# A change to a kernel

A Trainium2 kernel in raw Bass. Each change is traced through the code before it is run; then its result is given, and at the end why.

## The inputs

From the reference program:

~~~python
D_MODEL = 2048
BATCH = 1
SEQ = 256
DEPTH = 1
D_MIX = D_MODEL
D_RWKV = D_MIX // 2
RWKV_HEAD = 64
RWKV_HEADS = D_RWKV // RWKV_HEAD
D_POOL = D_MIX - D_RWKV
POOL_WINDOWS = (2, 4, 8, 16)
N_POOL_GROUPS = len(POOL_WINDOWS)
POOL_GROUP = D_POOL // N_POOL_GROUPS
DECAY_LORA = max(32, int(round(1.8 * D_RWKV ** 0.5 / 32)) * 32)
AAA_LORA = max(32, int(round(1.8 * D_RWKV ** 0.5 / 32)) * 32)
GATE_LORA = max(32, int(round(0.6 * D_RWKV ** 0.8 / 32)) * 32)
RWKV_SPLITS = (D_RWKV, 2 * D_RWKV, 3 * D_RWKV, 3 * D_RWKV + DECAY_LORA, 3 * D_RWKV + DECAY_LORA + AAA_LORA)
N_RWKV_COLS = 3 * D_RWKV + DECAY_LORA + AAA_LORA + GATE_LORA
D_IN = N_RWKV_COLS + D_POOL
D_FF = ((8 * D_MODEL // 3 + 255) // 256) * 256
CONV_WIDTH = 3
N_MOD = 6
RMS_EPS = 1e-6
GN_EPS = 64e-5
L2_EPS = 1e-12
D_CONV = D_MODEL // 2
N_HEADS = 16
N_KV_HEADS = 4
HEAD_DIM = 64
D_ATTN = N_HEADS * HEAD_DIM
D_KV = N_KV_HEADS * HEAD_DIM
WINDOW = 128
BLOCK = 128
ROPE_THETA = 10000.0
EPS = 1e-6
def setup_inputs(seed=0):
    out = dict(first_inputs(seed))
    for name, value in second_inputs(seed + 1).items():
        if name != "x":
            out[name + "_2"] = value
    return out
def setup_inputs(seed=0):
    import zlib
    import numpy as np
    out = dict(_drawn_inputs(seed))
    spreads = {}
    factors = {'a0': 3.887,
     'ln_x_w': 3.633,
     'ln_x_b': 8.0,
     'pool_b': 8.0,
     'conv_b': 7.147,
     'norm_mix_g_2': 2.962,
     'b_gate_2': 8.0,
     'sink_logits_2': 64.0,
     'norm_ffn_g_2': 14.03,
     'ffn_conv_b_2': 13.757,
     'norm_final_g_2': 7.875}
    for name, (base, spread) in spreads.items():
        noise = np.random.default_rng([zlib.crc32(name.encode()), seed]).standard_normal(out[name].shape)
        drawn = base * np.exp(spread * noise) if base else spread * noise
        out[name] = jnp.asarray(drawn.astype(out[name].dtype))
    for name, factor in factors.items():
        out[name] = (out[name] * factor).astype(out[name].dtype)
    return out
~~~

## The kernel

This version passes the check below. Parts that the changes do not touch are left out, as marked.

~~~python
from contextlib import ExitStack
import concourse.bass as bass
from concourse import mybir
ALU = mybir.AluOpType
ACT = mybir.ActivationFunctionType
AX = mybir.AxisListType
F32 = mybir.dt.float32
F32R = mybir.dt.float32r
P = 128
T = 256
DM = 2048
KT = DM // P
HEAD = 64
# ... lines 14 to 20 left out
CH = 64
# ... lines 22 to 24 left out
DKT = 15
# ... lines 26 to 92 left out
C_RES = {"ident": 0, "ones": 128, "headones": 256, "eps": 384, "rms_eps": 384, "gn_eps": 385}
# ... lines 94 to 103 left out
def quarters(s, n, part):
    if s == SEGMENTS - 1:
        return [2 * n + part] if n < SEG_HALVES else []
    first = n + n // 2
    return [first] if part == 0 else [first + 1] if n % 2 else []
# ... lines 109 to 132 left out
def blocks_program(nc, stream, x_in, param_in, lora_in, pool_w_in, pool_inv_in, res_in, wkv_in, att_in, out):
    with ExitStack() as ctx:
# ... lines 135 to 161 left out
        def layout(at=0):
# ... lines 163 to 189 left out
        zmat = rec("zmat", [P, 8, CH])
# ... lines 191 to 195 left out
        state = rec("state", [P, 2, 2, HEAD])
        faded = wssq[:, 0:2 * HEAD].rearrange("p (a n) -> p a n", a=2)
# ... lines 198 to 200 left out
        t2 = rec("t2", [P, 2, T])
# ... lines 202 to 228 left out
        row_norm, twice_norm, key_cols, group_cols = small[:, 26:28], small[:, 28:30], small[:, 0:8], small[:, 8:16]
        head_pair = res[:, 256:384].rearrange("p (h d) -> p h d", h=2)[:, :, 0]
        ident = res[:, 0:128]
# ... lines 232 to 240 left out
        bank = [ctx.enter_context(nc.psum_tensor(f"bank{n}", [P, 512], F32)) for n in range(4)]
        banks4 = ctx.enter_context(nc.psum_tensor("banks4", [P, 4, 512], F32))
        bank += [banks4[:, n] for n in range(4)]
        aux, ada = bank[2], bank[3]
        rstd, rstd_twice = aux[:, T:2 * T], ada[:, T:2 * T]
# ... lines 246 to 262 left out
        kk_cols, kk_wide, kk_scaled = sem("kk_cols"), sem("kk_wide"), sem("kk_scaled")
        gn_cols, gn_wide = sem("gn_cols"), sem("gn_wide")
# ... lines 265 to 272 left out
        inverse_ready = sem("inverse_ready")
        from_state, from_state_out, r_mm, r_ready, u_mm, u_ready = sem("from_state"), sem("from_state_out"), sem("r_mm"), sem("r_ready"), sem("u_mm"), sem("u_ready")
        s_mm, s_ready, y_mm, y_ready = sem("s_mm"), sem("s_ready"), sem("y_mm"), sem("y_ready")
        var_in, var_sum, gn_std, gn_out, mixed = (
            sem("var_in"), sem("var_sum"), sem("gn_std"), sem("gn_out"), sem("mixed"))
        pool_z, pool_mm, pool_out = sem("pool_z"), sem("pool_mm"), sem("pool_out")
        rot_mm, roped, vt_mm, vt_ready = sem("rot_mm"), sem("roped"), sem("vt_mm"), sem("vt_ready")
        score_mm, masked, shifted, expd, divided = sem("score_mm"), sem("masked"), sem("shifted"), sem("expd"), sem("divided")
        av_mm, av_ready = sem("av_mm"), sem("av_ready")
        kk_half, kk_raw, normed_y, convolved = sem("kk_half"), sem("kk_raw"), sem("normed_y"), sem("convolved")
        yahi_ready, ya_ready, merged, small_out = sem("yahi_ready"), sem("ya_ready"), sem("merged"), sem("small_out")
        pt_mm, pt_ready, o_mm, oahi_ready, oa_ready = sem("pt_mm"), sem("pt_ready"), sem("o_mm"), sem("oahi_ready"), sem("oa_ready")
        def tile_bank(t):
            if isinstance(t, tuple):
                return bank[((0, 1, 3, 7) if t[0] == "wout" else (4, 5, 6, 7))[t[1]]][:, :]
            for phase in ("up1", "up2"):
                n = t - FIRST_TILE[phase]
                if 0 <= n < TILES[phase]:
                    return bank[(0, 1, 4, 5)[n % 4]][:, :]
            n = t - FIRST_TILE["wout"]
            if 0 <= n < TILES["wout"]:
                return bank[(0, 1, 3, 7)[n % 4]][:, :]
            n = t - FIRST_TILE["ao"]
            if 0 <= n < TILES["ao"] and n % 4 < 2:
                return bank[(3, 7)[n % 4]][:, :]
            return bank[t % 2][:, :]
        def large_half(t):
            return tile_bank(t)[:, 0:T]
        def small_half(t):
            return tile_bank(t)[:, T:2 * T]
        def pcol(name, n, count=1):
            return par[:, bass.ds(PCOL[name] + n, count)] if not isinstance(n, int) else par[:, PCOL[name] + n:PCOL[name] + n + count]
        def one(t, n):
            if isinstance(n, int):
                return t[:, n]
            return t[:, bass.ds(n, 1)].rearrange("p o n -> p (o n)")
        def col(t, n):
            return t[:, n:n + 1] if isinstance(n, int) else t[:, bass.ds(n, 1)]
        def flat(t):
            return t.rearrange("p a b -> p (a b)")
        def half(e):
# ... lines 314 to 319 stand in the diff
            return t[:, n:n + 2] if isinstance(n, int) else t[:, bass.ds(n, 2)]
        FILLS = ["h1", "mixed", "h2", "u1", "gmix", "u2"]
        SUMS = ["x0", "x1", "x2", "x4", "x5"]
        READ_BEFORE = {"h1": 0, "mixed": 2 * (FIRST_CHUNK["wout"]), "h2": 2 * FIRST_CHUNK["up1"]}
        def make_chain(eng, counter):
            now = {"n": 0, "i": 0, "per": 0, "due": 0}
            def link(ins):
                now["n"] += 1
                ins.then_inc(counter, 1)
                eng.wait_ge(counter, now["n"] + now["per"] * now["i"])
            def enter(i, start, per):
                now["due"] = now["n"] + per
                now["n"] -= per * start
                now["i"], now["per"] = i, per
            def leave(start, times):
                per = now["per"]
                now["n"] += per * start
                assert now["n"] == now["due"], f"{now['n'] - now['due']} links more in the loop's body than said"
                now["n"] += per * (times - 1)
                now["i"], now["per"] = 0, 0
            return link, enter, leave
        block = ctx.enter_context(nc.Block())
        @block.sync
        def _(sp):
            sp.dma_start(par[:], param_in).then_inc(par_loaded, 16)
            sp.dma_start(res[:], res_in).then_inc(res_loaded, 16)
            def load(r):
                static, i, per = r
                dst = raw[:, static % RING].rearrange("p k n -> p (k n)")
                if isinstance(i, int):
                    src = stream[source(static + per * i)]
                else:
                    src = stream[bass.ds(per * i + source(static), 1)].rearrange("o p n -> p (o n)")
                sp.dma_start(dst, src).then_inc(raw_full[static % RING], 16)
            def load_four(phase):
                for n in range(4):
                    r = PLACE[FIRST_CHUNK[phase]] + n
                    freed(r - RING)
                    first, kt = RAW[0] if phase == "lora" else source(r - n), FOUR_ORDER[phase][4 * n]
                    src = stream[first:first + 4, :, kt * P:(kt + 4) * P].rearrange("j p n -> p j n")
                    dst = raw[:, r % RING].rearrange("p (j k) n -> p j (k n)", j=4)
# ... lines 361 to 399 left out
        def _(pe):
# ... lines 401 to 404 left out
            def blocks_product(k, t, blocks, pair, starts, stops, ready=None):
                for n, (b, kt) in enumerate(blocks):
# ... lines 407 to 410 left out
                    nc.tensor.matmul(tile_bank(t), wh, flat(pair[:, kt]), start=starts and n == 0, stop=False)
# ... lines 412 to 441 left out
            def ada_chunk(r, n):
# ... lines 443 to 447 left out
                for g in range(4):
                    mm = nc.tensor.matmul(ada[32 * g:32 * g + 32, :], crep[:, kt], src[:, 512 * g:512 * g + 512],
                                          start=kt == 0, stop=kt == KT - 1, tile_position=(0, 32 * g))
                mm.then_inc(ada_used, 1)
            def ada_turn(n):
                pe.wait_ge(ada_copied, n + 1)
                for b in range(4):
                    mm = nc.tensor.transpose(aux[:, b * P:(b + 1) * P], ada_row[:, b * P:(b + 1) * P], ident)
                mm.then_inc(ada_turned, 1)
            def stat(name):
# ... lines 458 to 470 left out
                token_sums(aux, ((ssq, one_col), (ft[:, 1], one_col))).then_inc(stat_ready, 1)
            def spread(dst, cols, signal):
                for b in range(2):
                    mm = nc.tensor.transpose(dst[:, b * P:(b + 1) * P], cols[:, b:b + 1].to_broadcast([P, P]), ident)
# ... lines 475 to 495 left out
            def lora_decay(j):
                if j >= 2:
                    pe.wait_ge(lora_out, 4 * (j - 2) + 4)
                for p in range(2):
                    for c in range(2):
                        d = (2 * j + p) * P + 64 * c
                        for w in range(2):
                            mm = nc.tensor.matmul(work[2 * (j % 2) + w][half(c), p * T:(p + 1) * T], lora_w[half(w), 0, d:d + 64],
                                                  lora_x[half(w), 0], start=True, stop=True, tile_position=(64 * w, 64 * c))
# ... lines 505 to 514 left out
            def hold(signal, value):
                pe.wait_ge(signal, value)
                pe.sem_inc(pe_held, 1)
            def products_step(g):
                hold(prep_done, g + 1)
                for j in range(4):
                    p, hh = j // 2, j % 2
                    for w in range(2):
                        for q in range(2):
                            rows, m = half(q), 4 * q + j
                            for e in range(2):
                                c = 2 * hh + e
                                dst = work[m // 2][half(e), (m % 2) * 256 + w * 128:(m % 2) * 256 + w * 128 + 128]
                                mm = nc.tensor.matmul(dst, bk[rows, p, w, c * CH:(c + 1) * CH],
                                                      ar[rows, p, c].rearrange("p a t -> p (a t)"), start=True, stop=True,
                                                      tile_position=(64 * q, 64 * e))
                            if hh == 1 and w == 1:
                                mm.then_inc(products, 1)
            def turn_step(g):
                pe.wait_ge(products_masked, 4 * g + 4)
                hold(token_shifted, LORA_CHUNKS + 6 + 6 * g)
                for n in range(12):
                    ph, w = n // 3, n % 3
                    p, hh = ph // 2, ph % 2
                    cols = slice(hh * P, hh * P + P)
                    dst = work[n // 4][:, (n % 4) * P:(n % 4 + 1) * P]
                    if w == 2:
                        mm = nc.tensor.matmul(dst, vraw[:, p, cols], centring[:], start=True, stop=True)
                    else:
                        mm = nc.tensor.transpose(dst, bk[:, p, w, cols], ident)
                    if n % 4 == 3:
                        mm.then_inc(turned, 1)
            def pairs(level, order):
                for ks in order:
                    for j in range(2):
                        for k in ks:
                            for e in range(2):
                                yield 2 * k + j, k, e, half_of(k, level, e)
# ... lines 553 to 555 left out
            def z_step(g, level):
                hold(level_ready, 6 * g + level + 1)
                if level == 0:
                    for m in range(8):
                        for e in range(2):
                            mm = nc.tensor.matmul(work[3][half(e), m * CH:(m + 1) * CH], bm[half(e), 0, m], eye[half(e), :],
                                                  start=True, stop=True, tile_position=(64 * e, 64 * e))
                else:
                    hold(level_done, 5 * g + level)
                    if level == 1:
                        hold(tok_ready, 3 * g + 3)
                    for m, k, e, t in pairs(level, PAIRS[level % 2]):
                        dst, cols = level_tile(k, level, m % 2)
                        mm = nc.tensor.matmul(dst[half(t), cols], bm[half(e), level % 2, m], tinvt[half(e), m], start=True,
                                              stop=True, tile_position=(64 * e, 64 * t))
                mm.then_inc(level_z, 1)
            def t_step(g, level):
                hold(level_zs, 5 * g + level)
                if level > 1:
                    hold(inverse_ready, 10 * g + 2 * level - 2)
                if level < 5:
                    for m, k, e, t in pairs(level, PAIRS[level % 2]):
                        dst, cols = level_tile(k, level, m % 2)
                        mm = nc.tensor.matmul(dst[half(e), cols], tinv[half(t), m], zmat[half(t), m], start=True,
                                              stop=True, tile_position=(64 * t, 64 * e))
                    mm.then_inc(level_t, 1)
                for m, k, e, t in pairs(level, ((0, 1), (3, 2))):
                    new = half_of(k, level + 1, e)
                    at = 128 * (k // 2) + CH * (m % 2)
                    mm = nc.tensor.matmul(work[2 if t == new else 3][half(new), at:at + CH], zmat[half(t), m], tinv[half(t), m],
                                          start=True, stop=True, tile_position=(64 * t, 64 * new))
                mm.then_inc(level_t, 1)
            def rows_of(c):
                hh, e = c // 2, c % 2
                return 64 * e, [(4 * q + 2 * p + hh, p, q, 2 * p + hh) for p in range(2) for q in range(2)]
            def av_step(g):
                hold(level_zs, 5 * g + 5)
                for hh in range(2):
                    for q in range(2):
                        for e in range(2):
                            for p in range(2):
                                at = (2 * hh + q) * CH
                                to = half_of(p, 0, e)
                                mm = nc.tensor.matmul(work[e][half(to), at:at + CH], nb[half(e), 4 * q + 2 * p + hh, 2],
                                                      tok[half(e), 2 * p + hh, 2, half(q)], start=True, stop=True,
                                                      tile_position=(64 * e, 64 * to))
                mm.then_inc(av_mm, 1)
            def r_step(g, c):
                hold(s_ready, 3 * g + c)
                for m, p, q, ph in rows_of(c)[1]:
                    to = half_of(p, 0, c % 2)
                    mm = nc.tensor.matmul(work[q][half(to), 256:256 + CH], ar[half(q), p, c, 0], state[half(q), c % 2, p],
                                          start=True, stop=True, tile_position=(64 * q, 64 * to))
                mm.then_inc(r_mm, 1)
                for p in range(2):
                    for q in range(2):
                        at = 2 * CH * c + p * CH
                        mm = nc.tensor.matmul(work[2][half(q), at:at + CH], state[half(q), c % 2, p], ar[half(q), p, c, 1],
                                              start=True, stop=True, tile_position=(64 * q, 64 * q))
                mm.then_inc(from_state, 1)
            def u_step(g, c):
                e = c % 2
                if c == 0:
                    hold(inverse_ready, 10 * g + 10)
                    hold(av_ready, g + 1)
                else:
                    hold(r_ready, 3 * g + c)
                for q in range(2):
                    for p in range(2):
                        at = half_of(p, 0, e)
                        src = av[half(at), 0, 0, q] if c == 0 else rs[half(at), e, q]
# ... lines 627 to 636 stand in the diff
                        cols = slice(64 * q, 64 * q + 64)
# ... lines 638 to 648 stand in the diff
                        for m, _, q, ph in heads[2 * p:2 * p + 2]:
                            rows = slice(64 * q, 64 * q + 64)
                            dst = work[3][rows, p * T + c * CH:p * T + (c + 1) * CH]
                            lhs = tok[e:e + 64, ph, 2, rows] if values is None else values[e:e + 64, 2 * p + q]
# ... lines 653 to 658 stand in the diff
            def head_columns(src):
# ... lines 660 to 671 stand in the diff
                if g == NGROUP - 1:
                    pe.wait_ge(mod_ready, 6)
                else:
                    pe.wait_ge(kk_scaled, g + 2)
# ... lines 676 to 685 stand in the diff
                head_columns(flat(t2[:])).then_inc(kk_sum, 1)
            def bonus_step(i):
                pe.wait_ge(bonus_in, i + 1)
                if i:
                    pe.wait_ge(gn_out, i)
                head_sum(t1).then_inc(bonus_sum, 1)
            def recurrence_step(n, g):
                first = {0: (products_step, ()), 1: (z_step, (0,)), 2: (t_step, (1,)), 3: (t_step, (2,)),
                         4: (t_step, (3,)), 5: (t_step, (4,)), 6: (t_step, (5,)), 7: (u_step, (0,)),
                         8: (r_step, (1,)), 10: (u_step, (2,)), 11: (r_step, (3,)), 13: (var_step, ())}
                then = {1: (z_step, (1,)), 2: (z_step, (2,)), 3: (z_step, (3,)), 4: (z_step, (4,)),
                        5: (z_step, (5,)), 6: (av_step, ()), 8: (u_step, (1,)), 9: (r_step, (2,)), 11: (u_step, (3,))}
                (first if g == NGROUP - 1 else then)[14] = (var_spread, ())
                states = {(7, 1): 0, (9, 0): 1, (10, 1): 2}
                for part, steps in ((0, first), (1, then)):
                    if (n, part) == (1, 0):
                        turn_step(g)
                    if n in steps:
                        step, more = steps[n]
# ... lines 705 to 713 stand in the diff
                k = 2 * FIRST_CHUNK["wkv"] + h
                t = FIRST_TILE["wkv"] + h // 2
                if h % 2 == 0 and q % 2 == 0:
                    tile_wait(t, 0, 0)
                if q % 2 == 0:
                    pe.wait_ge(lo_ready, k + 1)
                blocks = [(b, 8 * (h % 2) + b) for b in range(4 * (q % 2), 4 * (q % 2) + 4)]
                mm = blocks_product(k, t, blocks, act2, q % 4 == 0, q % 4 == 3)
                if q % 2 == 1:
                    mm.then_inc(half_used, 1)
            def opening():
                ada_chunk(ADA_PLACE[0], ADA0)
                for n in range(OPEN_FIRST, 16):
                    full_half("wkv", n, 0, 0, free=n < OPEN_FIRST + 4)
                    for j in LORA_AT.get(n, ()):
                        if j == 0:
                            pe.wait_ge(lora_loaded, 16)
                            pe.wait_ge(lora_act, 1)
                            pe.wait_ge(tile_sum, 4)
                        lora_decay(j)
                    if n == 6:
                        pe.wait_ge(lora_act, 3)
                    if 6 <= n <= 9:
                        lora_gate(n - 6)
                    for a in (1, 2) if n == OPEN_FIRST else (n,):
                        ada_chunk(ADA_PLACE[a], ADA0 + a)
                    if n == 6:
                        kk_step(0)
                    if n == 8:
                        kk_spread(0)
                    if n == 14:
                        bonus_step(0)
            def pool_step(j):
                pe.wait_ge(pool_z, j + 1)
                if j == 0:
                    pe.wait_ge(pool_loaded, 32)
                if j == 3:
                    pe.wait_ge(pool_out, 2)
                for d in range(2):
                    for k in range(2):
                        mm = nc.tensor.matmul(work[j % 3][:, d * T:(d + 1) * T], pool_w[:, j, k, d], mix[:, NR + 2 * j + k],
                                              start=k == 0, stop=k == 1)
                mm.then_inc(pool_mm, 1)
            def segment(s):
                last = s == SEGMENTS - 1
                for n in range(16):
                    steps = recurrence_step(n, s - 1)
                    for part in range(2):
                        for q in quarters(s, n, part):
                            quarter(s, q)
                        if part == 1 and n % 2 == 0 and not last:
                            for a in (n, n + 1):
                                ada_chunk(ADA_PLACE[KT * s + a], ADA0 + KT * s + a)
                        next(steps)
                        if n == 10 and part == 0 and not last:
# ... lines 769 to 822 left out
            for s in range(2):
                for p in range(2):
                    mm = nc.tensor.transpose(work[1][:, s * 256 + p * P:s * 256 + (p + 1) * P],
                                             qkv[:, 10 + p, s * P:(s + 1) * P], ident)
            mm.then_inc(vt_mm, 1)
            branches(1)
            def attend(n, i, kv):
# ... lines 830 to 833 left out
                if n == 1:
# ... lines 835 to 839 left out
                    for b in range(2):
                        for c in range(2):
                            for e in range(2):
                                at = b * P + 64 * c
                                mm = nc.tensor.matmul(work[1 + e][half(c), b * T:(b + 1) * T], qr[half(e), at:at + 64],
                                                      qkv[half(e), 8 + kv], start=True, stop=True, tile_position=(64 * e, 64 * c))
                                if b == 1 and c == 1:
                                    mm.then_inc(score_mm, 1)
                if n == 4:
                    pe.wait_ge(divided, j + 1)
                    for e in range(2):
                        for b in range(2):
                            for s in range(2):
                                mm = nc.tensor.transpose(work[1 + e][:, s * T + b * P:s * T + (b + 1) * P],
                                                         prob[:, e, b, s * P:(s + 1) * P], ident)
# ... lines 855 to 893 left out
        def _(act):
# ... lines 895 to 907 left out
            def std(name):
                act.wait_ge(stat_ready, SUMS.index(name) + 1)
                nc.scalar.activation(row_norm, aux[:, 0:2], ACT.Sqrt, bias=rms_eps, scale=1.0 / DM).then_inc(std_ready, 1)
# ... lines 911 to 936 left out
            nc.scalar.activation(crep[:], par[:, 0:KT].unsqueeze(2).to_broadcast([P, KT, 32]), ACT.Silu).then_inc(crep_ready, 1)
# ... lines 938 to 1000 left out
            def keys_out(g):
                act.wait_ge(av_mm, g + 1)
                nc.scalar.activation(av[:].rearrange("p e h q t -> p e (h q t)"), banks4[:, 0:2, 0:256], ACT.Copy).then_inc(av_ready, 1)
            def state_part(g, c):
                act.wait_ge(from_state, 3 * g + c)
                act.wait_ge(mixed, g)
                nc.scalar.activation(t2[:, :, c * CH:(c + 1) * CH], work[2][:, 2 * CH * c:2 * CH * (c + 1)].rearrange("p (a t) -> p a t", a=2),
                                     ACT.Copy).then_inc(from_state_out, 1)
            def variance_in(g):
                act.wait_ge(y_ready, g + 1)
                nc.scalar.activation(flat(zmat[:]), flat(t2[:]), ACT.Square).then_inc(var_in, 1)
            def group_std(g):
                act.wait_ge(var_sum, g + 1)
                nc.scalar.activation(group_cols, aux[:, 0:8], ACT.Sqrt, bias=gn_eps, scale=1.0 / HEAD).then_inc(gn_std, 1)
            def group_affine(g):
                act.wait_ge(gn_out, 1 + g)
                for p in range(2):
                    nc.scalar.activation(t2[:, p], t2[:, p], ACT.Identity, scale=pcol("ln_w", p + 2 * g), bias=pcol("ln_b", p + 2 * g))\
                        .then_inc(normed_y, 1)
            def decay_out(i):
                act.wait_ge(cumulated, i + 1)
                nc.scalar.activation(flat(ep[:]), flat(en[:]), ACT.Exp, scale=-EXP_HALF).then_inc(decays, 1)
                nc.scalar.activation(flat(ea[:]), flat(ea[:]), ACT.Exp, scale=-EXP_HALF).then_inc(decays, 1)
                act.wait_ge(decays, 2 + 3 * i)
                nc.scalar.activation(flat(en[:]), flat(en[:]), ACT.Exp, scale=EXP_HALF).then_inc(decays, 1)
            def square_keys(i):
                act.wait_ge(kk_raw, i + 1)
                nc.scalar.activation(flat(t2[:]), flat(kk), ACT.Square).then_inc(kk_sq, 1)
            def key_norm(i):
                act.wait_ge(kk_sum, i + 1)
                nc.scalar.activation(key_cols, aux[:, 0:8], ACT.Sqrt).then_inc(kk_norm, 1)
# ... lines 1032 to 1046 left out
            def segment(s):
                g, last = s - 1, s == SEGMENTS - 1
                for n in range(0 if s else OPEN_FIRST, 17):
# ... lines 1050 to 1071 left out
                    if last and n == 1:
                        act.dma_start(pool_w[:].rearrange("p g a b n -> p (g a b n)"), pool_w_in).then_inc(pool_loaded, 16)
                        act.dma_start(flat(pool_inv[:]), pool_inv_in).then_inc(pool_loaded, 16)
# ... lines 1075 to 1212 left out
            nc.scalar.activation(flat(vtok[:]), work[1][:, :], ACT.Copy).then_inc(vt_ready, 1)
            branches(1)
            def attend(n, i, kv):
# ... lines 1216 to 1224 left out
                if n == 4:
                    for e in range(2):
# ... lines 1227 to 1230 left out
                        nc.scalar.activation(flat(pt[:, 2 * e:2 * e + 2]), work[1 + e][:, :], ACT.Copy).then_inc(pt_ready, 1)
# ... lines 1232 to 1271 left out
        def _(dve):
# ... lines 1273 to 1295 left out
            def reciprocal_std(name):
                dve.wait_ge(std_ready, SUMS.index(name) + 1)
                nc.vector.reciprocal(row_norm, row_norm).then_inc(rows_ready, 1)
# ... lines 1299 to 1341 left out
            nc.vector.scalar_tensor_tensor(out=centring[:], in0=headones, scalar=-1.0 / HEAD, in1=ident, op0=ALU.mult, op1=ALU.add)\
                .then_inc(derived, 1)
            dve.wait_ge(derived, 4)
            def mod_columns(n):
                dve.wait_ge(ada_turned, n + 1)
                src = aux[:, :].rearrange("p (b g r) -> p g b r", b=4, g=4)[:, :, :, 0]
# ... lines 1348 to 1354 left out
            mod_columns(0)
            mod_columns(1)
            norm_scale(0, 1, "norm1_g")
            reciprocal_std("x0")
            spread_done("x0")
            cut_lo(0)
            cut_lo(1)
            fill_lo("h1", lambda n: col(gs[:, 0], n), 0, phase="lora")
            def token_shift(dst, t, mu):
                nc.vector.scalar_tensor_tensor(out=dst[:, 1:T], in0=joined[:, t % 2, 0:T - 1], scalar=mu, in1=dst[:, 1:T],
                                               op0=ALU.mult, op1=ALU.add).then_inc(token_shifted, 1)
            def join_first(j):
                if j >= 2:
                    dve.wait_ge(token_shifted, j - 1)
                join(joined[:, j % 2], "lora", j, four=True)
            def lora_shifted(j):
                dve.wait_ge(scaled, j + 1)
                token_shift(lora_x[:, j], j, pcol("mu", j))
            join_first(0)
            join_first(1)
            lora_shifted(0)
            join_first(2)
            lora_shifted(1)
            join_first(3)
            lora_shifted(2)
            def preparation(n, i):
                late = 1 if i else 0
                if n == 1:
                    if i == 0:
                        dve.wait_ge(lora_out, 4)
                        dve.wait_ge(wkv_loaded, 16)
                        link(nc.vector.tensor_copy(eye_pair.rearrange("p (m t) -> p m t", m=2), eye.unsqueeze(1).to_broadcast([P, 2, CH])))
                    for p in range(2):
                        ins = nc.vector.tensor_tensor_scan(en[:, p], scanmask, one(mix, p + 2 * i), 0.0, ALU.mult, ALU.add)
                        link(ins)
                    nc.vector.tensor_tensor(ea[:], en[:], kept(mix, 2 * i), ALU.subtract).then_inc(cumulated, 1)
                if n == 4 + 2 * late:
                    dve.wait_ge(token_shifted, LORA_CHUNKS + 2 + 6 * i)
                    nc.vector.tensor_scalar(kk[:, 0], kraw[:, 0], pcol("k_k", 2 * i), None, ALU.mult).then_inc(kk_half, 1)
                    dve.wait_ge(kk_half, i + 1)
                    nc.vector.tensor_scalar(kk[:, 1], kraw[:, 1], pcol("k_k", 2 * i + 1), None, ALU.mult).then_inc(kk_raw, 1)
# ... lines 1396 to 1402 stand in the diff
                    for p in range(2):
                        link(nc.vector.tensor_scalar(t1[:, p], one(aa, p + 2 * i), pcol("k_a", p + 2 * i), col(om_ka, p + 2 * i),
                                                     ALU.mult, ALU.add))
                    link(nc.vector.tensor_tensor(t1, t1, kraw[:], ALU.mult))
                if n == 9 + late:
                    dve.wait_ge(kk_wide, i + 1)
                    nc.vector.tensor_tensor(kk, kk, aux[:, :].rearrange("p (a t) -> p a t", a=2), ALU.mult).then_inc(kk_scaled, 1)
                    dve.wait_ge(kk_scaled, i + 1)
                    dve.wait_ge(decays, 3 * i + 3)
                    link(nc.vector.tensor_tensor(bk[:, :, 1], t1, en[:], ALU.mult))
                    link(nc.vector.tensor_tensor(bk[:, :, 0], kk, kept(aa, 2 * i), ALU.mult))
                    link(nc.vector.tensor_tensor(bk[:, :, 0], bk[:, :, 0], en[:], ALU.mult))
                if n == 10 + late:
                    link(nc.vector.scalar_tensor_tensor(out=t1[:, 0], in0=rraw[:, 0], scalar=pcol("r_k", 2 * i), in1=t1[:, 0],
                                                        op0=ALU.mult, op1=ALU.mult))
                    nc.vector.scalar_tensor_tensor(out=t1[:, 1], in0=rraw[:, 1], scalar=pcol("r_k", 2 * i + 1), in1=t1[:, 1],
                                                   op0=ALU.mult, op1=ALU.mult).then_inc(bonus_in, 1)
                if n == 14:
                    chunks = "p a (c t) -> p (a c) t"
                    arv = ar[:].rearrange("p a c w t -> p (a c) w t")
                    link(nc.vector.tensor_tensor(arv[:, :, 1], rraw[:].rearrange(chunks, c=4), ep[:].rearrange(chunks, c=4), ALU.mult))
                    link(nc.vector.scalar_tensor_tensor(out=arv[:, :, 0], in0=kk.rearrange(chunks, c=4), scalar=-1.0,
                                                        in1=ea[:].rearrange(chunks, c=4), op0=ALU.mult, op1=ALU.mult))
                    nc.vector.tensor_copy(dc[:].rearrange("p a c -> p (a c)"), ep[:].rearrange(chunks, c=4)[:, :, CH - 1])\
                        .then_inc(prep_done, 1)
            def bonus_value(i):
                dve.wait_ge(bonus_sum, i + 1)
                dve.wait_ge(token_shifted, LORA_CHUNKS + 6 + 6 * i)
                nc.vector.tensor_tensor(bv, aux[:, :].rearrange("p (a t) -> p a t", a=2), vraw[:], ALU.mult).then_inc(bonus_added, 1)
            def masked_products(g):
                for done, b in enumerate((0, 2, 1, 3)):
                    dve.wait_ge(products, 4 * g + done + 1)
                    nc.vector.tensor_tensor(nb[:, 2 * b:2 * b + 2].rearrange("p m (v w) t -> p (m v) (w t)", v=2),
                                            work[b][:, :].rearrange("p (m x) -> p m x", m=4),
                                            prodmask.unsqueeze(1).to_broadcast([P, 4, 128]), ALU.mult).then_inc(products_masked, 1)
            eyes = eye.unsqueeze(1).to_broadcast([P, 8, CH])
            eye_pairs = eye_pair.unsqueeze(1).unsqueeze(1).to_broadcast([P, 2, 2, 2 * CH])
            def mats(b):
                return b[:, :].rearrange("p (m t) -> p m t", m=8)
            def level_start(g):
                dve.wait_ge(level_ready, 6 * g + 1)
                link(nc.vector.tensor_tensor(tinv[:, 0:4], bm[:, 0, 0:4], eyes[:, 0:4], ALU.add))
                for e in range(2):
                    link(nc.vector.tensor_tensor(tinv[half(1 - e), 4:8], bm[half(e), 0, 4:8], eyes[half(e), 4:8], ALU.add))
                dve.wait_ge(level_z, 6 * g + 1)
                nc.vector.tensor_tensor(tinvt[:], mats(work[3]), eyes, ALU.add).then_inc(level_done, 1)
            def level_copy(g, level):
                dve.wait_ge(level_z, 6 * g + level + 1)
                nc.vector.tensor_tensor(four_pairs(zmat), level_out(level), eye_pairs, ALU.add).then_inc(level_zs, 1)
            def r_out(g, c):
                dve.wait_ge(r_mm, 3 * g + c)
                nc.vector.tensor_tensor(rs[:, c % 2], banks4[:, 0:2, 256:256 + CH], av[:, c % 2, c // 2], ALU.add).then_inc(r_ready, 1)
            def u_out(g, c):
                rows = half(c % 2)
                dve.wait_ge(u_mm, 4 * g + c + 1)
                nc.vector.tensor_copy(us[rows].rearrange("p (a q) t -> p a (q t)", a=2), banks4[rows, 0:2, 0:2 * CH])\
                    .then_inc(u_ready, 1)
            def s_out(g, c):
                dve.wait_ge(s_mm, 3 * g + c + 1)
                for p in range(2):
                    fresh, fade = work[2][:, p * HEAD:(p + 1) * HEAD], dc[:, p, c:c + 1]
                    new = state[:, (c + 1) % 2, p]
                    if c == 0:
                        ins = nc.vector.tensor_scalar(new, fresh, fade, None, ALU.mult)
                    else:
                        ins = nc.vector.scalar_tensor_tensor(out=new, in0=fresh, scalar=fade, in1=faded[:, p], op0=ALU.mult,
                                                             op1=ALU.add)
                ins.then_inc(s_ready, 1)
            def fade(g, c):
                dve.wait_ge(s_ready, 3 * g + c)
                for p in range(2):
                    ins = nc.vector.tensor_scalar(faded[:, p], state[:, c % 2, p], dc[:, p, c:c + 1], None, ALU.mult)
                link(ins)
            def y_out(g):
                dve.wait_ge(y_mm, 4 * g + 4)
                outputs = work[3][:, :].rearrange("p (a t) -> p a t", a=2)
                link(nc.vector.tensor_copy(t2[:, :, 0:CH], outputs[:, :, 0:CH]))
                dve.wait_ge(from_state_out, 3 * g + 3)
# ... lines 1481 to 1487 stand in the diff
            def finish_group(g):
                dve.wait_ge(normed_y, 2 * g + 2)
                link(nc.vector.tensor_tensor(t2[:], t2[:], bv, ALU.add))
                nc.vector.tensor_tensor(kept(mix, 2 * g), t2[:], kept(g_sb, 2 * g), ALU.mult).then_inc(mixed, 1)
            def recurrence(n, g):
                if n == 0:
                    masked_products(g)
                if n == 1:
                    level_start(g)
                    level_copy(g, 1)
                if 2 <= n <= 5:
                    level_copy(g, n)
                if n == 7:
                    u_out(g, 0)
                    s_out(g, 0)
                    fade(g, 1)
                if n == 8:
                    u_out(g, 1)
                if n == 9:
                    s_out(g, 1)
                    fade(g, 2)
                    r_out(g, 2)
                if n == 10:
                    u_out(g, 2)
                    s_out(g, 2)
                if n == 11:
                    u_out(g, 3)
                if n == 12:
                    y_out(g)
                if n == 13:
                    normalise(g)
                if n == (14 if g == NGROUP - 1 else 15):
                    scale_group(g)
                if n == (14 if g == NGROUP - 1 else 16):
                    finish_group(g)
            def joined_tile(s, m):
                t = FIRST_TILE["wkv"] + wkv_tile(s, m)
                pooled = m - 6 if s == 0 else m + 2
                kept_whole = s == SEGMENTS - 1 or m >= 6
                dve.wait_ge(half_used, 2 * FIRST_CHUNK["wkv"] + 2 * wkv_tile(s, m) + 2)
                halves = tile_bank(t).rearrange("p (h t) -> p t h", h=2)
# ... lines 1529 to 1536 left out
            def segment(s):
                last = s == SEGMENTS - 1
                for n in range(0 if s else OPEN_FIRST, 17):
# ... lines 1540 to 1555 left out
                    if s == 0 and 6 <= n <= 9:
                        j = n - 6
                        dve.wait_ge(lora_mm, 5 + j)
                        link(nc.vector.tensor_copy(flat(g_sb[:, 2 * j:2 * j + 2]), work[j][:, :]))
# ... lines 1560 to 1733 left out
            nc.vector.reciprocal(twice_norm, twice_norm).then_inc(twice_rows, 1)
# ... lines 1735 to 1786 left out
            def attend(n, i, kv):
# ... lines 1788 to 1794 left out
                if n == 1:
                    for e in range(2):
# ... lines 1797 to 1799 left out
                        nc.vector.scalar_tensor_tensor(out=flat(prob[:, e]), in0=work[1 + e][:, :], scalar=HEAD ** -0.5, in1=band,
# ... lines 1801 to 1803 left out
                    sink = pcol("sink", 8 * kv + 2 * i, 2).unsqueeze(2).to_broadcast([P, 2, 2])
# ... lines 1805 to 1808 left out
                if n == 3:
                    dve.wait_ge(expd, 5 * j + 5)
                    link(nc.vector.tensor_tensor(small[:, 12:16], small[:, 12:16], small[:, 8:12], ALU.add))
                    link(nc.vector.reciprocal(small[:, 12:16], small[:, 12:16]))
# ... lines 1813 to 1839 left out
            with dve.Fori(0, 4) as i:
                enter(i, 0, 8)
                for n in range(8):
# ... lines 1843 to 1845 left out
                    part = (n // 2) % 2
                    dve.wait_ge(small_out, n + 1 + 8 * i)
                    nc.vector.tensor_tensor(yb[:, 2 * part + n % 2], large_half(t), prob[:, part, n % 2], ALU.add)\
                        .then_inc(tile_sum, 1)
                    dve.wait_ge(tile_sum, t + 1 + 8 * i)
                    link(nc.vector.tensor_tensor(yb[:, 2 * part + n % 2], yb[:, 2 * part + n % 2], one(gates[:, :, n % 2], ct),
                                                 ALU.mult))
                    if n % 2 == 1:
                        nc.vector.tensor_tensor(ft[:, part], yb[:, 2 * part], yb[:, 2 * part + 1], ALU.add).then_inc(merged, 1)
                        dve.wait_ge(ahi_ready, 16 * FILLS.index("gmix") + n // 2 + 1 + 4 * i)
                        nc.vector.tensor_tensor(one(gated2[:, :, 1], ct), ft[:, part], one(gated2[:, :, 0], ct).bitcast(F32), ALU.subtract)\
# ... lines 1857 to 1872 left out
            for q in range(4):
                nc.vector.tensor_tensor(x[:, 4 * q:4 * q + 4], x[:, 4 * q:4 * q + 4],
                                        rstd.unsqueeze(1).to_broadcast([P, 4, T]), ALU.mult).then_inc(xnew, 1)
        @block.gpsimd
        def _(pool):
# ... lines 1878 to 1898 left out
            def levels(g):
                pool.wait_ge(products_masked, 4 * g + 4)
                for level in range(6):
# ... lines 1902 to 1904 left out
                    mask = cw[:, 256 + CH * level:256 + CH * (level + 1)].unsqueeze(1).to_broadcast([P, 8, CH])
# ... lines 1906 to 1912 left out
            for j in range(NPOOL):
# ... lines 1914 to 1922 left out
                link(nc.gpsimd.tensor_tensor(dst[:, :, 16:16 + T], src[:, :, 16:16 + T],
                                             pool_inv[:, j].unsqueeze(1).to_broadcast([P, 2, T]), ALU.mult))
# ... lines 1925 to 1936 left out
def _down_chunks(w):
# ... lines 1938 to 1941 left out
    for c in range(3):
        part = t[:, :, DKT * c:DKT * c + DKT]
        m = part.shape[2]
        out[:, c, :, 0:min(m, 8)] = part[:, :, 0:8]
        out[:, c, :, 8:8 + m - 8] = part[:, :, 8:m]
# ... lines 1947 to 1950 left out
def _constants():
# ... lines 1952 to 1961 left out
    half = HEAD // 2
# ... lines 1963 to 1973 left out
def kernel(**inputs):
# ... lines 1975 to 1987 left out
    cols = np.concatenate([np.arange(64 * h, 64 * h + 64) for h in order])
    q0 = 3 * DR
    q8 = _chunks(w_in2[:, q0:q0 + DR][:, cols])
# ... lines 1991 to 1994 left out
    wa = _chunks(np.concatenate([a["w_out_a_2"][0], a["w_o_attn_2"][0][cols]], 0))
# ... lines 1996 to 2004 left out
    at = 0
# ... lines 2006 to 2052 left out
~~~

## The check

Each version is built for the chip and then run in the instruction-level simulator with its race detector on. The run must end, and the outputs must be finite and agree with the reference within bounds. A version can fail by a data race, a semaphore race, a deadlock, NaN or inf, wrong values, a read of memory that it has not written, or a refusal by the build. The simulator fills memory that was never written with NaN and refuses most reads of bytes that still belong to an earlier tile.

## Change 1, to the kernel above

~~~diff
--- before.py
+++ after.py
@@ -314,6 +314,8 @@
             return slice(64 * e, 64 * e + 64)
         def level_out(level):
             return banks4[:, 0:2, 0:256].rearrange("p b (s x) -> p b s x" if level % 2 else "p b (s x) -> p s b x", s=2)
+        def by_head(t):
+            return t.rearrange("p a (b n) -> p (a b) n", n=HEAD)
         def four_pairs(t):
             return t[:].rearrange("p (a b m) t -> p a b (m t)", a=2, b=2)
         def kept(t, n):
@@ -627,10 +629,7 @@
                         mm = nc.tensor.matmul(work[p][half(e), q * CH:(q + 1) * CH], tinv[half(at), 4 * q + 2 * p + c // 2], src,
                                               start=True, stop=True, tile_position=(64 * at, 64 * e))
                 mm.then_inc(u_mm, 1)
-            def s_step(g, c):
-                hold(u_ready, 4 * g + c + 1)
-                if c:
-                    hold(from_state_out, 3 * g + c)
+            def s_products(g, c):
                 e, heads = rows_of(c)
                 for keys, values, pair in ((1, None, 0), (0, us, 0), (1, None, 1), (0, us, 1)):
                     for m, p, q, ph in heads[2 * pair:2 * pair + 2]:
@@ -638,11 +637,8 @@
                         rhs = tok[e:e + 64, ph, 2, cols] if values is None else values[e:e + 64, 2 * p + q]
                         mm = nc.tensor.matmul(work[2][cols, p * HEAD:(p + 1) * HEAD], tok[e:e + 64, ph, keys, cols], rhs,
                                               start=values is None, stop=values is not None, tile_position=(e, 64 * q))
-                mm.then_inc(s_mm, 1)
-            def y_step(g, c):
-                hold(u_ready, 4 * g + c + 1)
-                if c == 0:
-                    hold(av_ready, g + 1)
+                    yield mm
+            def y_products(g, c):
                 e, heads = rows_of(c)
                 for p in range(2):
                     for values in (None, us):
@@ -653,6 +649,23 @@
                             mm = nc.tensor.matmul(dst, lhs, nb[e:e + 64, m, 3 if values is None else 1],
                                                   start=values is None, stop=values is not None,
                                                   tile_position=(e, 64 * q))
+                        yield mm
+            def s_step(g, c):
+                hold(u_ready, 4 * g + c + 1)
+                if c:
+                    hold(from_state_out, 3 * g + c)
+                else:
+                    hold(av_ready, g + 1)
+                outputs = y_products(g, c - 1) if c else iter(())
+                for mm in s_products(g, c):
+                    y_last = next(outputs, None)
+                mm.then_inc(s_mm, 1)
+                if c:
+                    y_last.then_inc(y_mm, 1)
+            def y_step(g, c):
+                hold(u_ready, 4 * g + c + 1)
+                for mm in y_products(g, c):
+                    pass
                 mm.then_inc(y_mm, 1)
             def head_sum(src):
                 return nc.tensor.matmul(aux[:, :], headones, flat(src[:, :]), start=True, stop=True)
@@ -660,12 +673,9 @@
                 for j in range(4):
                     mm = nc.tensor.matmul(aux[:, 2 * j:2 * j + 2], src[:, j * P:(j + 1) * P], head_pair, start=True, stop=True)
                 return mm
-            def spread_heads(cols):
+            def spread_heads(spread_out):
                 for j in range(4):
-                    for h in range(2):
-                        mm = nc.tensor.matmul(aux[HEAD * h:HEAD * h + HEAD, j * P:(j + 1) * P],
-                                              cols[:, 2 * j + h:2 * j + h + 1].to_broadcast([P, HEAD]), ident,
-                                              start=True, stop=True, tile_position=(0, HEAD * h))
+                    mm = nc.tensor.transpose(aux[:, j * P:(j + 1) * P], spread_out[:, j * P:(j + 1) * P], ident)
                 return mm
             def var_step(g):
                 pe.wait_ge(var_in, g + 1)
@@ -676,10 +686,10 @@
                 head_columns(flat(zmat[:])).then_inc(var_sum, 1)
             def var_spread(g):
                 pe.wait_ge(gn_cols, g + 1)
-                spread_heads(group_cols).then_inc(gn_wide, 1)
+                spread_heads(flat(zmat[:])).then_inc(gn_wide, 1)
             def kk_spread(i):
                 pe.wait_ge(kk_cols, i + 1)
-                spread_heads(key_cols).then_inc(kk_wide, 1)
+                spread_heads(flat(zmat[:] if i else t2[:])).then_inc(kk_wide, 1)
             def kk_step(i):
                 pe.wait_ge(kk_sq, i + 1)
                 pe.wait_ge(mod_ready, i + 2)
@@ -705,9 +715,8 @@
                         step(g, *more)
                     if (n, part) in states:
                         s_step(g, states[n, part])
-                        y_step(g, states[n, part])
-                    if (n, part) == (12, 0):
-                        y_step(g, 3)
+                    if (n, part) in ((11, 0), (12, 0)):
+                        y_step(g, n - 9)
                     yield part
             def quarter(s, q):
                 h = wkv_half(s, q // 2)
@@ -1396,7 +1405,8 @@
                 if n == 7 + 2 * late:
                     dve.wait_ge(kk_norm, i + 1)
                     link(nc.vector.tensor_scalar(key_cols, key_cols, L2_EPS, None, ALU.max))
-                    nc.vector.reciprocal(key_cols, key_cols).then_inc(kk_cols, 1)
+                    link(nc.vector.reciprocal(key_cols, key_cols))
+                    nc.vector.tensor_copy(zmat[:] if i else by_head(t2), key_cols.unsqueeze(2).to_broadcast([P, 8, HEAD])).then_inc(kk_cols, 1)
                 if n == 8:
                     if i == 0:
                         dve.wait_ge(lora_out, 16)
@@ -1481,7 +1491,8 @@
                 nc.vector.tensor_tensor(t2[:, :, CH:T], t2[:, :, CH:T], outputs[:, :, CH:T], ALU.add).then_inc(y_ready, 1)
             def normalise(g):
                 dve.wait_ge(gn_std, g + 1)
-                nc.vector.reciprocal(group_cols, group_cols).then_inc(gn_cols, 1)
+                link(nc.vector.reciprocal(group_cols, group_cols))
+                nc.vector.tensor_copy(zmat[:], group_cols.unsqueeze(2).to_broadcast([P, 8, HEAD])).then_inc(gn_cols, 1)
             def scale_group(g):
                 dve.wait_ge(gn_wide, g + 1)
                 nc.vector.tensor_tensor(flat(t2[:]), flat(t2[:]), aux[:, :], ALU.mult).then_inc(gn_out, 1)
~~~

### Trace

1. Hunks in order.
- `by_head`: a view of `t2` `[P, 2, 256]` as `[P, 8, 64]`.
- `s_step` becomes the generator `s_products` (PSUM `work[2]`), and `y_step` becomes `y_products` (`work[3]`).
- New `s_step`: interleaves s products of chunk c with y products of chunk c-1; holds on `u_ready`, `from_state_out`, `av_ready`; increments `s_mm`, `y_mm`. New `y_step` holds on `u_ready` only.
- `spread_heads`: four full transposes into `aux` from `zmat` or `t2` replace eight broadcast matmuls.
- Schedule: `y_step(g, 2)` at (11,0), `y_step(g, 3)` at (12,0).
- VectorE: broadcast copies into `zmat` or `t2`; `kk_cols` and `gn_cols` move onto these copies.

2. Counts per group. `s_step` runs for c = 0, 1, 2, so `s_mm` gets 3, matching `s_mm, 3 * g + c + 1`. `y_mm` gets one from `s_step(1)`, one from `s_step(2)` and two from `y_step`, total 4, matching `y_mm, 4 * g + 4`. Both generators yield four times, so `y_last` is the last y matmul. Each matmul carries one increment. Counts agree.

3. Does the interleave break accumulation groups? s products accumulate in `work[2]`, y products in `work[3]`. `work[n]` is taken as `banks4[:, n]`, since `keys_out` reads `banks4[:, 0:2]` after `av_step` writes `work[e]`. A start in one bank does not clear bits in the other. Within each bank the order start(p0), stop(p0), start(p1), stop(p1) is unchanged. The sums survive.

4. Do row tiles collide within one step? In `s_step(1)`, s products use row 64 into `work[2]` and y(0) uses row 0 into `work[3]`. These are different banks. In `s_step(2)`, s uses row 0 and y(1) uses row 64, again in separate banks. The interleave is sound on this point.

5. Row tiles across steps in `work[3]`. The Trainium skill, page "PSUM — Partial Sum Buffer", states that two TensorE writes from different row tiles of one tiling mode into one bank × quadrant collide unless software synchronises them. The writers are:
- y(0): row 0, in `s_step(1)` at (9,0).
- y(1): row 64, in `s_step(2)` at (10,1).
- y(2): row 0, at (11,0).
- y(3): row 64, at (12,0).

y(0) to y(1): `s_step(2)` holds `u_ready >= 4g+3`. That comes from `u_out(g, 2)`, which waits on `u_mm` from `u_step(2)` at (10,0), issued after y(0). The Trainium skill, page "TensorE: Matmul & The Clock Gate", states that matmuls start and end in program order, so y(0) has ended. y(2) to y(3): the hold `u_ready >= 4g+4` follows `u_step(3)` at (11,1), issued after y(2). Both pairs are ordered.

6. y(1) to y(2). y(1) writes `work[3][rows q, p*T+64 : p*T+128]` with `tile_position=(64, 64q)`, and its last matmul is the last instruction of `s_step(2)`. y(2) writes `work[3][rows q, p*T+128 : p*T+192]` with `tile_position=(0, 64q)`. The bank and partitions are the same and the row tile differs. What lies between them?
- (11,0) first issues `quarters(s, 11, 0)`, for example quarter 16 when s is not last. With `q % 2 == 0` it waits on `lo_ready` and possibly `tile_wait`, neither tied to y(1). In the last segment, a quarter is issued only if `n < SEG_HALVES`, a value left out.
- `first[11]` is `r_step(g, 3)`, with `hold(s_ready, 3g+3)`. `s_out(g, 2)` produces that value after `s_mm >= 3g+3`.
- In the new `s_step`, `s_mm` sits on the last s matmul, which is issued before the last y yield (two y(1) matmuls). So `s_ready` does not prove that y(1) ended.
- `y_step(g, 2)` holds `u_ready >= 4g+3`, already met before `s_step(2)` began.

No semaphore covers completion of the last two y(1) matmuls before y(2) starts. Between them stand eight `r_step` matmuls plus any quarter, in queue order only. Queue order gives ordered starts and ends, but row tiles run concurrently, which is why the PSUM rule demands synchronisation. In the version before, y(1) at (9,0) and y(2) at (10,1) were separated by the `u_step(2)` → `u_ready` round trip; the move removes it.

7. How strong is step 6? `r_step(3)` itself has a matmul with `tile_position=(0, ...)` and others at (64, 64) between the two, and the `hold` stalls TensorE for a VectorE round trip, so real overlap in time is unlikely. The check, however, fails on accesses that nothing orders. The full-array `wkv` matmuls in between use every row group; the Trainium skill does not say whether such a matmul separates two row tiles. The suspicion stays open.

8. `us` overwrite. `u_out(g, c)` writes `us[half(c % 2)]`, and y(c) now reads it later. y(0) at (9,0) reads half 0; `u_out(2)` waits on `u_mm` from (10,0), issued later, so it is ordered by matmul completion order. y(1) at (10,1) reads half 1; `u_out(3)` follows `u_step(3)` at (11,1). y(2) and y(3) precede the next group's `u_step`. No overwrite comes early.

9. `work[3]` against `t_step(5)` output. Its first y writer moves from (7,1) to (9,0), which is later, and follows `inverse_ready, 10g+10` in `u_step(0)`. `y_out` still waits for all four increments. The `av_ready` hold moves into `s_step(0)`, after the same hold in `u_step(0)`.

10. Transpose values. Before: `aux[64h+d, jP+t] = cols[t, 2j+h]`. Now `flat(zmat)[t, 128j + 64h + d] = cols[t, 2j+h]`, and the transpose gives the same element. Shapes are 128×128 into `aux` fp32. The dtypes of `zmat`, `t2` and `ident` stand in lines left out.

11. `zmat` in `normalise`. The earlier reader is `head_columns(flat(zmat))`, chained by `var_sum` → `group_std` → `gn_std`, which `normalise` waits on. The spread reads after `gn_cols`. The next writer, `level_copy(g+1, 1)`, follows `scale_group` on VectorE, which waits on `gn_wide`. The `link` orders the reciprocal before the copy. Ordered throughout.

12. `zmat` in `preparation`, i ≥ 1, n = 9. The earlier TensorE readers are `t_step(5)` at n = 6; VectorE has passed `u_out(g, 0)`, waiting on `u_mm`, issued after them. The earlier VectorE write, `level_copy(5)`, is covered by the same chain through `level_zs`. The next writer, `variance_in(g)` on ScalarE, waits on `y_ready`. `y_out` at n = 12 follows the `kk_wide` wait at n = 10 on VectorE, so the transposes have ended. Ordered.

13. `t2` for i = 0. The copy at n = 7 follows `kk_norm` ← `kk_sum`, so the read of the squares is complete. The next writer, `state_part(0, 1)`, waits on `from_state` from a matmul issued after `kk_spread(0)`. Safe.

14. Weighing. Counts, values and the new SBUF reuse all close on quoted waits. The one open item is step 6: y(1) at row 64 and y(2) at row 0 write the same quadrants of `work[3]`, and `s_mm` is attached ahead of the last y(1) matmuls, so no semaphore orders them. It arises in every group, first for g = 0. Against it stand the intervening matmuls, which may count as separation. The forecast is a PSUM bank conflict reported as a data race, with a pass as the next most likely outcome.

Verdict before the run: it fails with a data race (chance of passing: 42 in 100).

### Result

The version failed with a data race.

~~~text
PsumBankConflict: PSUM bank conflict (core 0): PE WRITE(banks4) and the earlier PE WRITE(banks4) both use PSUM bank 7, partitions 0-31, and nothing orders them: the earlier instruction is PE instruction #1170 and engine PE is only synchronized with PE instructions through #1169. PSUM collision: two Tensor Engine matmuls from different row tiles (stationary operands at SBUF partitions 64 and 0, tiling mode 64x64) write the same PSUM bank quadrant (partitions 0-63 and 0-63) without ordering. The PE array runs different row tiles of one tiling mode concurrently; on trn2 this is NRT error 1004 (PSUM_COLLISION) at 4 or more fp32 columns per matmul and silently wrong sums at 1-2 columns.
Prior Instruction I-1976 :  PE Matmult out=[dt.float32@banks4_set+1856:[[2048, 64], [1, 64]]] in=[dt.float32@nb_58_set+131648:[[2048, 64], [1, 64]], dt.float32@us_65_set+16512:[[256, 64], [1, 64]]] start_tensor_calc=False stop_tensor_calc=True tile_size=(64, 64) tile_position=(64, 0) 
Current Instruction I-2000 :  PE Matmult out=[dt.float32@banks4_set+1664:[[2048, 64], [1, 64]]] in=[dt.float32@nb_58_set+448:[[2048, 64], [1, 64]], dt.float32@tok_62_set+640:[[1536, 64], [1, 64]]] start_tensor_calc=True stop_tensor_calc=False tile_size=(64, 64) tile_position=(0, 0) 
~~~

## Trying a fix

Step 6 found it: I-1976 is `y(1)`, p=1, q=0, at offset 1536+256+64; I-2000 is `y(2)`, p=0, at 1536+128. Since #1170 follows the last s matmul, `s_mm` omits it. Each y pair must precede its s pair.

~~~diff
--- before.py
+++ after.py
@@ -657,7 +657,7 @@
                 else:
                     hold(av_ready, g + 1)
-                outputs = y_products(g, c - 1) if c else iter(())
-                for mm in s_products(g, c):
-                    y_last = next(outputs, None)
+                outputs = y_products(g, c - 1) if c else (None,) * 4
+                for y_last, mm in zip(outputs, s_products(g, c)):
+                    pass
                 mm.then_inc(s_mm, 1)
                 if c:
~~~

`zip` draws the y pair before the s pair, so the last s matmul, carrying `s_mm`, follows all of y(1). `s_out(g, 2)` and the `s_ready` hold in `r_step(g, 3)` then order y(2) behind it. Both generators still yield four times, c = 0 gets four `None`, and the increments and sums are unchanged. The remaining risk is a second fault in the `zmat` or `t2` reuse that this one hid; the printed waits speak against it. Chance of passing: 86 in 100.

The patched version passed the check.

The patched version passed the check, though it was not run on a chip. The patch cures the fault: the matmul that carries `s_mm` now follows every y matmul of its step. "Each y pair must precede its s pair" asks too much: it is enough that the last y pair is issued before that matmul. The interleave stays whole, but `s_out` at c = 1 and 2 now also waits for the last y pair. A PE wait for `y_mm` to reach `4 * g + 2` before y(2) would order the pair as well, since that increment sits on the last y(1) matmul.

## Why change 1 failed

The deciding rule is in the message and in the Trainium skill, page "PSUM — Partial Sum Buffer", which agree: different row tiles of one tiling mode writing one bank quadrant need software synchronisation.

Before the change, `u_step(g, 2)` and the `u_ready` hold lay between the two chunks, so the wait for VectorE's copy covered the y matmuls of chunk 1.

On a chip an overlap would raise error 1004, but the VectorE round trip through `s_out` likely lets both matmuls finish first; not run.

The trace in hindsight. Step 6 decided it: it named chunk 1 at row 64 against chunk 2 at row 0 in `work[3]`, and saw `s_mm` attached ahead of the last two y matmuls.

The result settles step 7 for the checker only in part: the eight `r_step` matmuls in queue order did not separate the pair. The message does not show whether the full-array `wkv` matmuls that step 7 named also lay between them. Overlap on a chip stays open.

Steps 10, 12 and 13 rested on left-out lines: dtypes and call sites. Step 13's "next writer, `state_part(0, 1)`" was a guess; `square_keys(1)` likely writes `t2` earlier. The patched version keeps those lines and passed. The message does not confirm step 14's "first for g = 0".

To carry over. When matmuls are moved or interleaved, list the consecutive writers of each PSUM bank and 32-partition quadrant with their row tile. For each change of row tile within one tiling mode, check that an explicit drain lies between, or that a wait traces back to an increment on the earlier writer's last matmul or on a later matmul, not on one issued just before it.
